# A change to a kernel

A Trainium2 kernel in Tile for eight cores. Each change is traced through the code before it is run; then its result is given, and at the end why.

## The reference

~~~python
import math, functools
import jax, jax.numpy as jnp
from jax import lax
import numpy as np
D_MODEL = 2048
BATCH = 1
SEQ = 256
DEPTH = 2
N_META = 16
N_MIXERS = 2
N_SC_LAYERS = (DEPTH + 1) // 2
N_GDN_LAYERS = DEPTH // 2
SC_WIDTH = 3
GDN_NK = 16
GDN_NV = 32
GDN_DK = 128
GDN_DV = 128
GDN_QK_DIM = GDN_NK * GDN_DK
GDN_V_DIM = GDN_NV * GDN_DV
GDN_CONV_DIM = 2 * GDN_QK_DIM + GDN_V_DIM
GDN_PROJ_DIM = GDN_CONV_DIM + GDN_V_DIM + 2 * GDN_NV
GDN_CONV_WIDTH = 4
CHUNK = 64
D_FF = ((math.ceil(8 * D_MODEL / 3) + 255) // 256) * 256
NORM_EPS = 1e-6
L2_EPS = 1e-6
kernel_name = "hybrid_shortconv_gdn_meta"
def rmsnorm(x, w):
    xf = x.astype(jnp.float32)
    y = xf * lax.rsqrt(jnp.mean(xf * xf, axis=-1, keepdims=True) + NORM_EPS)
    return (y * w.astype(jnp.float32)).astype(x.dtype)
def l2norm(x):
    return x * lax.rsqrt(jnp.sum(x * x, axis=-1, keepdims=True) + L2_EPS)
def causal_depthwise_conv(u, w):
    width = w.shape[0]
    length = u.shape[1]
    up = jnp.pad(u, ((0, 0), (width - 1, 0), (0, 0)))
    return sum(w[j] * up[:, j:j + length] for j in range(width))
def short_conv_mixer(h, w_in, conv_w, w_out):
    b_gate, c_gate, u = jnp.split(h @ w_in, 3, axis=-1)
    y = b_gate * causal_depthwise_conv(c_gate * u, conv_w)
    return y @ w_out
def chunked_gated_delta_rule(q, k, v, g, beta):
    bsz, length, nh, dk = q.shape
    dv = v.shape[-1]
    pad_front = (-N_META) % CHUNK
    pad_back = (-(length + pad_front)) % CHUNK
    n = (length + pad_front + pad_back) // CHUNK
    def prep(t):
        t = jnp.pad(t, [(0, 0), (pad_front, pad_back)] + [(0, 0)] * (t.ndim - 2))
        t = t.reshape((bsz, n, CHUNK) + t.shape[2:])
        return jnp.moveaxis(t, 3, 1)
    q, k, v, g, beta = map(prep, (q, k, v, g, beta))
    q = q * (dk ** -0.5)
    g = jnp.cumsum(g, axis=-1)
    causal = jnp.tril(jnp.ones((CHUNK, CHUNK), dtype=bool))
    strict = jnp.tril(jnp.ones((CHUNK, CHUNK), dtype=bool), k=-1)
    decay = jnp.exp(jnp.where(causal, g[..., :, None] - g[..., None, :], -jnp.inf))
    k_beta = k * beta[..., None]
    v_beta = v * beta[..., None]
    a_mat = jnp.where(strict, jnp.einsum('bhncd,bhnsd->bhncs', k_beta, k) * decay, 0.0)
    eye = jnp.eye(CHUNK, dtype=a_mat.dtype)
    t_mat = lax.linalg.triangular_solve(eye + a_mat, jnp.broadcast_to(eye, a_mat.shape),
                                        left_side=True, lower=True)
    u_c = jnp.einsum('bhncs,bhnsv->bhncv', t_mat, v_beta)
    w_c = jnp.einsum('bhncs,bhnsd->bhncd', t_mat, k_beta * jnp.exp(g)[..., None])
    qk = jnp.einsum('bhncd,bhnsd->bhncs', q, k) * decay
    q_g = q * jnp.exp(g)[..., None]
    k_tail = k * jnp.exp(g[..., -1:] - g)[..., None]
    g_last = jnp.exp(g[..., -1])
    def step(state, inp):
        w_i, u_i, qg_i, qk_i, kt_i, gl_i = inp
        v_new = u_i - jnp.einsum('bhcd,bhdv->bhcv', w_i, state)
        o_i = jnp.einsum('bhcd,bhdv->bhcv', qg_i, state) + jnp.einsum('bhcs,bhsv->bhcv', qk_i, v_new)
        state = state * gl_i[..., None, None] + jnp.einsum('bhcd,bhcv->bhdv', kt_i, v_new)
        return state, o_i
    xs = tuple(jnp.moveaxis(t, 2, 0) for t in (w_c, u_c, q_g, qk, k_tail, g_last))
    s0 = jnp.zeros((bsz, nh, dk, dv), jnp.float32)
    _, o = lax.scan(step, s0, xs)
    o = jnp.transpose(o, (1, 0, 3, 2, 4)).reshape(bsz, n * CHUNK, nh, dv)
    return o[:, pad_front:pad_front + length]
def gated_deltanet_mixer(h, w_in, conv_w, a_log, dt_bias, norm_w, w_out):
    bsz, length, _ = h.shape
    proj = h @ w_in
    qkv, z, b, a = jnp.split(proj, [GDN_CONV_DIM, GDN_CONV_DIM + GDN_V_DIM,
                                    GDN_CONV_DIM + GDN_V_DIM + GDN_NV], axis=-1)
    qkv = jax.nn.silu(causal_depthwise_conv(qkv, conv_w))
    q, k, v = jnp.split(qkv.astype(jnp.float32), [GDN_QK_DIM, 2 * GDN_QK_DIM], axis=-1)
    rep = GDN_NV // GDN_NK
    q = jnp.repeat(l2norm(q.reshape(bsz, length, GDN_NK, GDN_DK)), rep, axis=2)
    k = jnp.repeat(l2norm(k.reshape(bsz, length, GDN_NK, GDN_DK)), rep, axis=2)
    v = v.reshape(bsz, length, GDN_NV, GDN_DV)
    beta = jax.nn.sigmoid(b.astype(jnp.float32))
    g = -jnp.exp(a_log.astype(jnp.float32)) * jax.nn.softplus(
        a.astype(jnp.float32) + dt_bias.astype(jnp.float32))
    o = chunked_gated_delta_rule(q, k, v, g, beta)
    zf = z.astype(jnp.float32).reshape(bsz, length, GDN_NV, GDN_DV)
    o = rmsnorm(o, norm_w) * jax.nn.silu(zf)
    return o.reshape(bsz, length, GDN_V_DIM).astype(h.dtype) @ w_out
def swiglu_ffn(h, w_gate, w_up, w_down):
    return (jax.nn.silu(h @ w_gate) * (h @ w_up)) @ w_down
def setup_float32(seed: int = 0) -> dict:
    key = jax.random.key(0)
    ks = jax.random.split(key, 20)
    f32 = jnp.float32
    def nrm(k, shape, fan_in):
        return jax.random.normal(k, shape, f32) * (fan_in ** -0.5)
    def gain(k, shape):
        return 1.0 + 0.02 * jax.random.normal(k, shape, f32)
    return {
        "x": jax.random.normal(ks[0], (BATCH, SEQ, D_MODEL), f32),
        "meta_tokens": jax.random.normal(ks[1], (N_META, D_MODEL), f32),
        "mixer_norm": gain(ks[2], (DEPTH, D_MODEL)),
        "ffn_norm": gain(ks[3], (DEPTH, D_MODEL)),
        "sc_w_in": nrm(ks[4], (N_SC_LAYERS, D_MODEL, 3 * D_MODEL), D_MODEL),
        "sc_conv_w": nrm(ks[5], (N_SC_LAYERS, SC_WIDTH, D_MODEL), SC_WIDTH),
        "sc_w_out": nrm(ks[6], (N_SC_LAYERS, D_MODEL, D_MODEL), D_MODEL),
        "gdn_w_in": nrm(ks[7], (N_GDN_LAYERS, D_MODEL, GDN_PROJ_DIM), D_MODEL),
        "gdn_conv_w": nrm(ks[8], (N_GDN_LAYERS, GDN_CONV_WIDTH, GDN_CONV_DIM), GDN_CONV_WIDTH),
        "gdn_a_log": jnp.log(jax.random.uniform(ks[9], (N_GDN_LAYERS, GDN_NV), f32, 1.0, 16.0)),
        "gdn_dt_bias": 1.0 + 0.1 * jax.random.normal(ks[10], (N_GDN_LAYERS, GDN_NV), f32),
        "gdn_norm_w": gain(ks[11], (N_GDN_LAYERS, GDN_DV)),
        "gdn_w_out": nrm(ks[12], (N_GDN_LAYERS, GDN_V_DIM, D_MODEL), GDN_V_DIM),
        "ffn_w_gate": nrm(ks[13], (DEPTH, D_MODEL, D_FF), D_MODEL),
        "ffn_w_up": nrm(ks[14], (DEPTH, D_MODEL, D_FF), D_MODEL),
        "ffn_w_down": nrm(ks[15], (DEPTH, D_FF, D_MODEL), D_FF),
        "final_norm": gain(ks[16], (D_MODEL,)),
    }
def reference_float32(x, meta_tokens, mixer_norm, ffn_norm, sc_w_in, sc_conv_w, sc_w_out,
              gdn_w_in, gdn_conv_w, gdn_a_log, gdn_dt_bias, gdn_norm_w, gdn_w_out,
              ffn_w_gate, ffn_w_up, ffn_w_down, final_norm):
    bsz = x.shape[0]
    meta = jnp.broadcast_to(meta_tokens.astype(x.dtype)[None], (bsz, N_META, D_MODEL))
    h = jnp.concatenate([meta, x], axis=1)
    for i in range(DEPTH):
        j = i // N_MIXERS
        hn = rmsnorm(h, mixer_norm[i])
        if i % N_MIXERS == 0:
            h = h + short_conv_mixer(hn, sc_w_in[j], sc_conv_w[j], sc_w_out[j])
        else:
            h = h + gated_deltanet_mixer(hn, gdn_w_in[j], gdn_conv_w[j], gdn_a_log[j],
                                         gdn_dt_bias[j], gdn_norm_w[j], gdn_w_out[j])
        h = h + swiglu_ffn(rmsnorm(h, ffn_norm[i]), ffn_w_gate[i], ffn_w_up[i], ffn_w_down[i])
    return rmsnorm(h, final_norm)[:, N_META:]
_drawn_inputs = setup_float32
def setup_float32(seed=0):
    import zlib
    import numpy as np
    out = dict(_drawn_inputs(seed))
    spreads = {}
    factors = {'ffn_norm': 3.412,
     'gdn_dt_bias': 64.0,
     'gdn_norm_w': 40.046,
     'final_norm': 8.417,
     'gdn_a_log': 8.0}
    for name, (base, spread) in spreads.items():
        noise = np.random.default_rng([zlib.crc32(name.encode()), seed]).standard_normal(out[name].shape)
        drawn = base * np.exp(spread * noise) if base else spread * noise
        out[name] = __import__('jax').numpy.asarray(drawn.astype(out[name].dtype))
    for name, factor in factors.items():
        out[name] = (out[name] * factor).astype(out[name].dtype)
    return out
def setup_inputs():
    return {k: jnp.asarray(v).astype(jnp.bfloat16) for k, v in setup_float32(0).items()}
def reference(**inputs):
    out = reference_float32(**{k: v.astype(jnp.float32) for k, v in inputs.items()})
    return jax.tree.map(lambda v: v.astype(jnp.bfloat16), out)
~~~

## The kernel

This version passes the check below. Parts that the changes do not touch are left out, as marked.

~~~python
import numpy as np
import concourse.bass as bass
from concourse import mybir
BF = mybir.dt.bfloat16
F32 = mybir.dt.float32
AF = mybir.ActivationFunctionType
ALU = mybir.AluOpType
ET = mybir.EngineType
G8 = [list(range(8))]
ALL = ("core_a", "core_b", "hbm")
NT = 272
EPS = 1e-6
RING = 9
JS = {0: (0, 1, 5, 2, 3, 4), 1: (5, 2, 3, 0, 1, 4)}
JD = {0: (0, 1, 2, 3, 5, 4), 1: (2, 3, 0, 1, 5, 4)}
CH = [(0, 16), (16, 128), (144, 128)]
def input_shard_spec():
    return {
        "x": (None, None, ALL),
        "meta_tokens": (None, ALL),
        "mixer_norm": (None, ALL),
        "ffn_norm": (None, ALL),
# ... lines 23 to 32 left out
def _consts():
    import ml_dtypes
    s = np.arange(128)[:, None]
    c = np.arange(128)[None, :]
    blocks = [-1.0 * (s == c), (s <= c), (s > c)]
    for l in range(7):
        b = 1 << l
        blocks.append((s // (2 * b) == c // (2 * b)) & (s // b % 2 == 0) & (c // b % 2 == 1))
    cb = np.concatenate([np.asarray(m, np.float32) for m in blocks], axis=1)
    return cb.astype(ml_dtypes.bfloat16)
def kernel(tc, ins, outs):
    nc = tc.nc
    from contextlib import ExitStack
    es = ExitStack()
    with es:
        _body(tc, nc, ins, outs, es)
def _body(tc, nc, ins, outs, es):
# ... lines 50 to 52 left out
    lp = es.enter_context(tc.sbuf_pool(name="lp", bufs=1))
    pp = es.enter_context(tc.psum_pool(name="pp", bufs=1))
    def acc(name):
        return pp.tile([128, 512], F32, name=name, tag="acc", bufs=4)
    def msc(name, dt=F32):
        return pp.tile([128, 512 if dt == F32 else 1024], dt, name=name, tag="ms", bufs=4)
    mm = nc.tensor.matmul
    seq = {"prev": [], "cur": [], "cls": None}
    def nosync(d, p):
        tc.add_manual_dep(d.ins, p.ins.name, mybir.DependencyInfo(mybir.DependencyClass.NoSync, mybir.DependencyReason.DATA), reason="order")
    def act(cls, out, in_, fn, **kw):
        if cls != seq["cls"]:
            seq["prev"], seq["cur"], seq["cls"] = seq["cur"] or seq["prev"], [], cls
        d = nc.scalar.activation(out, in_, fn, **kw)
        for p in seq["prev"]:
            nosync(d, p)
        seq["cur"].append(d)
        return d
    def slab(tag, name):
        return xp.tile([128, 2176], BF, name=name, tag=tag)
    x, meta = ins["x"], ins["meta_tokens"]
    hraw12 = cp.tile([128, 2, 256], BF, name="hraw12")
    hraw0 = cp.tile([16, 256], BF, name="hraw0")
# ... lines 76 to 81 left out
    idb_t = cp.tile([128, 128], BF, name="idb_t")
    nc.gpsimd.memset(idb_t[:], 1.0)
    nc.gpsimd.affine_select(out=idb_t[:], in_=idb_t[:], pattern=[[-1, 128]], compare_op=ALU.is_equal, fill=0.0, base=0, channel_multiplier=1)
    rows = [lp.tile([4, 128], BF, name="rows_m"), lp.tile([16, 128], BF, name="rows_a"), lp.tile([48, 128], BF, name="rows_b")]
    for t in rows:
        nc.vector.memset(t[:], 0.0)
    R_MN, R_FN, R_SCC, R_GC, R_GN = 0, 4, 8, 14, 46
# ... lines 89 to 93 left out
    cb = cp.tile([128, 10, 128], BF, name="cb")
    ident, nident, tle, mgt = idb_t[:], cb[:, 0], cb[:, 1], cb[:, 2]
    alog = cp.tile([128, 4], BF, name="alog")
    dtb = cp.tile([128, 4], BF, name="dtb")
    fnb = cp.tile([128, 256], BF, name="fnb")
    def row_loads():
        gcw = ins["gdn_conv_w"]
        dl = nc.sync.dma_start
        for r0, k, o in ((0, 2, pid_s * 256), (8, 2, pid_s * 256 + 2048), (16, 4, pid_s * 512 + 4096)):
            dl(out=rows[2][r0:r0 + 4 * k, :], in_=gcw[0, :, bass.ds(o, 128 * k)].rearrange("t (j p) -> t j p", p=128))
        dl(out=rows[2][32:33, :], in_=ins["gdn_norm_w"][:, :])
    def late_loads(after):
        def dl(out, in_):
            d = nc.sync.dma_start(out=out, in_=in_)
            tc.add_manual_dep(d.ins, after.ins.name, mybir.DependencyInfo(mybir.DependencyClass.Sync, mybir.DependencyReason.DATA), reason="throttle")
        dl(out=cb[:], in_=cbt[:, :].rearrange("p (m c) -> p m c", m=10))
        dl(out=alog[:], in_=ins["gdn_a_log"][:, :].broadcast_to([128, 4]))
        dl(out=dtb[:], in_=ins["gdn_dt_bias"][:, :].broadcast_to([128, 4]))
        dl(out=fnb[:], in_=ins["final_norm"][:].rearrange("(o f) -> o f", o=1).broadcast_to([128, 256]))
    eps_t = cp.tile([128, 1], F32, name="eps_t")
    nc.vector.memset(eps_t[:], EPS)
    qeps_t = cp.tile([128, 1], F32, name="qeps_t")
    nc.vector.memset(qeps_t[:], 128.0 * EPS * EPS)
    ones_b = cp.tile([128, 128], BF, name="ones_b")
    nc.vector.memset(ones_b[:], 1.0)
    ones_f = cp.tile([8, 128], F32, name="ones_f")
    nc.vector.memset(ones_f[:], 1.0)
    wrm = cp.tile([128, 1], F32, name="wrm")
    nc.vector.memset(wrm[:], 1.0)
    wrm2 = cp.tile([128, 1], F32, name="wrm2")
    ea = cp.tile([128, 4], F32, name="ea")
    def preload(cls, fn):
        act(cls, wrm2[:], wrm[:], fn)
    preload("rs", AF.Abs_reciprocal_sqrt)
    specs = []
    def add(cols, fn, tag="w4", k=8):
        specs.append((cols, fn, tag, k))
        return len(specs) - 1
    def half(w, col, n, i):
        return lambda t: nc.sync.dma_start(out=t, in_=w[:, bass.ds(col, n)].rearrange("(r i p) c -> p i r c", i=2, p=128)[:, i])
    def half_s(w, c0, n, i):
        return lambda t: nc.sync.dma_start(out=t, in_=w[:, c0:c0 + n].rearrange("(r i p) c -> p i r c", i=2, p=128)[:, i])
    w_in = ins["sc_w_in"][0]
    S_IN = {}
# ... lines 138 to 140 left out
    S_OUT = [add(256, half_s(ins["sc_w_out"][0], 0, 256, i)) for i in range(2)]
    def add_w7(l):
        wg, wu = ins["ffn_w_gate"][l], ins["ffn_w_up"][l]
        def w7(i, q):
            def f(t):
                def src(w, a, b):
                    return w[:, a:b].rearrange("(r i p) c -> p i r c", i=2, p=128)[:, i, 4 * q:4 * q + 4]
                return [nc.sync.dma_start(out=t[:, :, 0:448], in_=src(wg, 256, 704)),
                        nc.sync.dma_start(out=t[:, :, 448:512], in_=src(wu, 640, 704)),
                        nc.sync.dma_start(out=t[:, :, 512:896], in_=src(wu, 256, 640))]
            return f
        gu7 = {}
# ... lines 153 to 156 left out
    def add_ffn(l, gu7=None):
        wg, wu, wd = ins["ffn_w_gate"][l], ins["ffn_w_up"][l], ins["ffn_w_down"][l]
        gu4 = {}
        for i in range(2):
            gu4["g", i] = add(256, half_s(wg, 0, 256, i))
            gu4["u", i] = add(256, half_s(wu, 0, 256, i))
        if gu7 is None:
            gu7 = add_w7(l)
        def dn(j):
            w = wd.rearrange("(r q) c -> q r c", q=704)
            if j < 5:
                return lambda t: nc.sync.dma_start(out=t, in_=w[128 * j:128 * j + 128])
            return lambda t: [nc.sync.dma_start(out=t[64 * q:64 * q + 64, 0:4], in_=w[640:704, 4 * q:4 * q + 4]) for q in range(2)]
# ... lines 170 to 173 left out
    S_BA = add(64, lambda t: nc.sync.dma_start(out=t, in_=w_g[:, 12288:12352].rearrange("(t p) c -> p t c", p=128)), "wba", 16)
    S_K = [add(256, half(w_g, pid_s * 256 + 2048, 256, i)) for i in range(2)]
    S_Z, S_V = [], []
# ... lines 177 to 180 left out
    S_Q = [add(256, half(w_g, pid_s * 256, 256, i)) for i in range(2)]
    w_go = ins["gdn_w_out"][0]
    def gout(c):
        return lambda t: nc.sync.dma_start(out=t, in_=w_go[1024 * c:1024 * (c + 1), :].rearrange("(k p) c -> p k c", p=128))
    S_GO = [add(256, gout(c)) for c in range(4)]
    F1 = add_ffn(1, W7)
    bufs = {"w4": RING, "w7": 4, "wba": 1}
    live = {"w4": 0, "w7": 0, "wba": 0}
# ... lines 189 to 191 left out
    def release(limit, after=None):
        state["limit"], state["after"] = limit, after
        pump()
    def pump(upto=None):
        while state["next"] < min(state["limit"], len(specs)):
            j = state["next"]
            cols, fn, tag, k = specs[j]
            if live[tag] >= bufs[tag]:
                assert upto is None or j > upto, (j, upto, tag)
                break
            t = wp.tile([128, k, cols], BF, name=f"w{j}", tag=tag, bufs=bufs[tag])
            ds = fn(t[:])
            ds = ds if isinstance(ds, list) else [ds]
            assert live[tag] < bufs[tag]
            if state["after"] is not None:
                for d in ds:
                    tc.add_manual_dep(d.ins, state["after"].ins.name, mybir.DependencyInfo(mybir.DependencyClass.Sync, mybir.DependencyReason.DATA), reason="throttle")
                state["after"] = None
            for d, kb in zip(ds, {1: [k * cols // 4], 2: [128, 128], 3: [448, 64, 384]}[len(ds)]):
                lag, tot = 1, kb
                while lag <= len(hist) and tot < (1400 if 3 <= j < 9 else 900):
                    tot += hist[-lag][1]
                    lag += 1
                if len(hist) >= lag:
                    tc.add_manual_dep(d.ins, hist[-lag][0].ins.name, mybir.DependencyInfo(mybir.DependencyClass.Sync, mybir.DependencyReason.DATA), reason="throttle")
# ... lines 217 to 220 left out
    def W(j):
        if j not in wt:
            pump(j)
        return wt[j]
    def free(*js):
        for j in js:
            live[specs[j][2]] -= 1
        pump()
# ... lines 229 to 231 left out
    hres = cp.tile([128, 2, NT], F32, name="hres")
    vec = cp.tile([128, 64], F32, name="vec")
    cdg = cp.tile([128, 38, 128], BF, name="cdg")
    def vectors(t, a, n, k, after=None):
        pv = msc("pv", BF)
        d = nc.tensor.transpose(pv[:, 0:n], t[:], ident[0:n, 0:n])
        if after is not None:
            nosync(d, after)
        nc.vector.tensor_copy(vec[:, a:a + k], pv[:, 0:k])
        if after is not None and n == 48:
            nc.vector.tensor_scalar(vec[:, a:a + 32], vec[:, a:a + 32], 0.5, None, op0=ALU.mult)
    def diags(a, b, after=None):
        d = nc.gpsimd.tensor_tensor(cdg[:, a:b], ident.unsqueeze(1).broadcast_to([128, b - a, 128]),
                                vec[:, R_SCC + a:R_SCC + b].unsqueeze(2).broadcast_to([128, b - a, 128]), ALU.mult)
        if after is not None:
            nosync(d, after)
    vectors(rows[0], 0, 4, 4)
    def rstd_of(ps_ap, n, scale, name):
        r = lp.tile([128, n], F32, name=name, tag="rstd", bufs=2)
        act("rs", r[:], ps_ap, AF.Abs_reciprocal_sqrt, bias=eps_t[:, 0:1], scale=scale)
        return r
    def xg(name, shape, dt=BF):
        return xp.tile(shape, dt, name=name)
    cc1_out = {"x0": slab("e0", "g_x0")[:].rearrange("p (r c) -> p r c", r=8), "x1": slab("e1", "g_x1")[:].rearrange("p (r c) -> p r c", r=8)}
    for nm in ["y0", "y1", "h10", "h11", "a0", "a1", "a2", "a3", "a4", "a5"]:
        cc1_out[nm] = slab("g_" + nm, "g_" + nm)[:].rearrange("p (r c) -> p r c", r=8)
    for nm in ["s0", "s1", "s2"]:
        cc1_out[nm] = xp.tile([8, NT], F32, name="g_" + nm, tag="g_" + nm)[:]
    cc1_names = list(cc1_out) + ["h20", "h21"]
    cc1_shared = list(cc1_out.values())
    cc1_out["h20"], cc1_out["h21"] = cc1_out["y0"], cc1_out["y1"]
    def send(cc, d, nm, src, m=128):
        dst = d[nm]
        k = list(d).index(nm)
        if len(dst.shape) == 2:
            inc = cc.remote_dma_broadcast_einops(dst[:], src, remote_sem=cc.sems[k], repeat="R p f -> S (R p) f")
        elif len(dst.shape) == 4:
            inc = cc.remote_dma_broadcast_einops(dst[:], src, remote_sem=cc.sems[k], repeat="R p a f -> S p R a f")
        else:
            inc = cc.remote_dma_broadcast_einops(dst[0:m], src, remote_sem=cc.sems[k], repeat="R p f -> S p R f")
        cc.wait_inc(cc.sems[k], inc, acquire=[dst[:] if len(dst.shape) == 2 else dst[0:m]])
    sqd = []
    def warm(k, after):
        wps = acc("warm")
        for q in range(k):
            d = mm(wps[:], lhsT=ones_b[:], rhs=cdg[:, 0:4], start=True, stop=True)
            if q == 0:
                nosync(d, after)
    def h_out(cc, d, ps, i, n, wcol, names, stat_ps, o=0, first=False, defer=None):
        hs = hres[:, i, o:o + n]
        if first:
            nc.vector.tensor_copy(hs, ps)
        else:
            nc.vector.tensor_tensor(hs, ps, hs, ALU.add)
        src = ps if first else hs
        hw = lp.tile([128, n], BF, name="hw", tag="hw", bufs=4)
        last_hw[0] = nc.scalar.activation(hw[:], src, AF.Copy, scale=vec[:, wcol + i:wcol + i + 1])
        if names[i] is not None:
            send(cc, d, names[i], hw[:])
        sq = lp.tile([128, n], BF, name="sq", tag="sq", bufs=2)
        sqd.append(nc.scalar.activation(sq[:], src, AF.Square))
        def stat():
            return mm(stat_ps[0:1, 0:n], lhsT=ones_b[:, 0:1], rhs=sq[:], start=(i == 0), stop=(i == 1))
        if defer is None:
            stat()
        else:
            defer.append(stat)
        return hw
    def stat_out(cc, d, nm, stat_ps, n):
        st = lp.tile([1, n], F32, name="st", tag="st", bufs=2)
        c = nc.vector.tensor_copy(st[:], stat_ps[0:1, 0:n])
        send(cc, d, nm, st[:])
        return c
    last_stat = [None]
    last_ac = [None]
    last_hw = [None]
    def stat_in(d, nm, n, name):
        ps = msc("pstat")
        d = mm(ps[:, 0:n], lhsT=ones_f[:], rhs=d[nm][:], start=True, stop=True)
        last_stat[0] = d
        return rstd_of(ps[:, 0:n], n, 1.0 / 2048, name)
    def glu(g_ps, u_ps, rs, n, pa, shift=0):
        m = pa
        gs = lp.tile([128, n], BF, name="gs", tag="gs", bufs=2)
        d = nc.vector.tensor_tensor(gs[0:m], g_ps, rs[0:m], ALU.mult)
        if last_ac[0] is not None:
            nosync(d, last_ac[0])
        us = lp.tile([128, n], BF, name="us", tag="us", bufs=2)
        nosync(nc.vector.tensor_tensor(us[0:m], u_ps, rs[0:m], ALU.mult), d)
        sl = lp.tile([128, n], BF, name="sl", tag="sl", bufs=2)
        act("silu", sl[0:m], gs[0:m], AF.Silu)
        ac = lp.tile([128, n], BF, name="ac", tag="ac", bufs=3)
        last_ac[0] = nc.vector.tensor_tensor(ac[0:m], sl[0:m], us[0:m], ALU.mult)
        return ac
    def gu_w(F, j):
        gu4, gu7, _ = F
        if j < 2:
            return (lambda i, r: W(gu4["g", i])[:, r, 128 * j:128 * j + 128],
                    lambda i, r: W(gu4["u", i])[:, r, 128 * j:128 * j + 128])
        if j < 5:
            a = 128 * (j - 2)
            return (lambda i, r: W(gu7[i, r // 4])[:, r % 4, a:a + 128],
                    lambda i, r: W(gu7[i, r // 4])[:, r % 4, 512 + a:512 + a + 128])
        return (lambda i, r: W(gu7[i, r // 4])[:, r % 4, 384:512],)
    last_gu = [None]
    def ffn_gu(F, cc, d, hn, rs, n, names, last=True, hook=None):
        gu4, gu7, _ = F
        for j in JS[F is F1]:
            ws = gu_w(F, j)
            pss = [acc("gu") for _ in ws]
            for w, ps in zip(ws, pss):
                for i in range(2):
                    for r in range(8):
                        last_gu[0] = mm(ps[:, 0:n], lhsT=w(i, r), rhs=hn[i][:, r, 0:n], start=(i == 0 and r == 0), stop=(i == 1 and r == 7))
            if hook is not None and j == JS[F is F1][0]:
                hook(last_gu[0])
            if j < 5:
                ac = glu(pss[0][:, 0:n], pss[1][:, 0:n], rs, n, 128)
                send(cc, d, names[j], ac[:])
            else:
                ac = glu(pss[0][0:64, 0:n], pss[0][64:128, 0:n], rs, n, 64)
                send(cc, d, names[j], ac[0:64], 64)
                nc.scalar.dma_start(out=d[names[j]][64:128, 0:4], in_=d[names[j]][0:64, 4:8])
            if last and j == 1:
                free(*gu4.values())
            if last and j == 4:
                free(*gu7.values())
    with tc.collective(replica_groups=G8, shared_outs=cc1_shared, sems=len(cc1_out)) as cc:
        stp = msc("stp")
        for i in range(2):
            pt = pp.tile([128, 1024], BF, name="pt", tag="acc", bufs=4)
            for n in range(3):
                o, m = CH[n]
                nc.tensor.transpose(pt[:, o:o + m], hraw[n][0:m, i * 128:(i + 1) * 128], ident[0:m, 0:m])
            h_out(cc, cc1_out, pt[:, 0:NT], i, NT, R_MN, ["x0", "x1"], stp, first=True)
        stat_out(cc, cc1_out, "s0", stp, NT)
        vectors(rows[1], 4, 16, 10)
        diags(0, 6)
        rs0 = stat_in(cc1_out, "s0", NT, "rs0")
        rsq = lp.tile([128, NT], F32, name="rsq", tag="cv", bufs=2)
# ... lines 372 to 374 left out
        for wi in (1, 2, 0):
            for i in range(2):
                ps = acc(f"sc{wi}") if wi else msc("sc0")
                for ii in range(2):
                    for r in range(8):
                        lastmm = mm(ps[:, 0:NT], lhsT=W(S_IN[wi, ii])[:, r, 128 * i:128 * i + 128], rhs=xT[ii][:, r, :],
                                    start=(ii == 0 and r == 0), stop=(ii == 1 and r == 7))
                        if wi == 2 and i == 0 and ii == 0 and r == 0:
                            nosync(lastmm, last_stat[0])
                pss[wi, i] = ps
                if i == 1:
                    free(S_IN[wi, 0], S_IN[wi, 1])
                if wi == 1:
                    cs = lp.tile([128, NT], BF, name="cs", tag="gs", bufs=2)
                    nc.vector.tensor_tensor(cs[:], ps[:, 0:NT], rsq[:], ALU.mult)
                    cus[i] = cs
                elif wi == 2:
                    cu = lp.tile([128, NT + 2], BF, name="cu", tag="cu", bufs=2)
# ... lines 393 to 397 left out
                    ts[i] = lp.tile([128, NT], BF, name="tcv", tag="bs", bufs=2)
                    nc.vector.tensor_tensor(ts[i][:], cv[:, 0:NT], rs0[:], ALU.mult)
                else:
                    y = lp.tile([128, NT], BF, name="y", tag="ac", bufs=3)
                    yop = nc.vector.tensor_tensor(y[:], ps[:, 0:NT], ts[i][:], ALU.mult)
                    send(cc, cc1_out, f"y{i}", y[:])
        release(F0[1][0, 1], yop)
        yg = [cc1_out["y0"], cc1_out["y1"]]
        pm = [acc("so0"), acc("so1")]
        for ii in range(2):
            for m in range(2):
                for r in range(8):
                    d = mm(pm[m][:, 0:NT], lhsT=W(S_OUT[ii])[:, r, 128 * m:128 * m + 128], rhs=yg[ii][:, r, :],
                           start=(ii == 0 and r == 0), stop=(ii == 1 and r == 7))
                    if ii == 0 and r == 0:
                        nosync(d, lastmm)
                    if ii == 0 and m == 0 and r == 7:
                        vectors(rows[2], 14, 48, 48, after=d)
# ... lines 416 to 420 left out
        for m in range(2):
            h_out(cc, cc1_out, pm[m][:, 0:NT], m, NT, R_FN, ["h10", "h11"], stp)
        st1 = stat_out(cc, cc1_out, "s1", stp, NT)
        release(S_K[0], st1)
        late_loads(st1)
# ... lines 426 to 428 left out
        rs1 = stat_in(cc1_out, "s1", NT, "rs1")
        ffn_gu(F0, cc, cc1_out, hn, rs1, NT, [f"a{j}" for j in range(6)])
        release(S_V[0][0], last_ac[0])
        preload("rs", AF.Abs_reciprocal_sqrt)
        pm = [acc("dn0"), acc("dn1")]
# ... lines 434 to 450 left out
    def four(tag, name):
        return slab(tag, name)[:, 0:2048].rearrange("p (l h c) -> p l h c", l=4, h=4)
# ... lines 453 to 455 left out
    x0t = lp.tile([16, 4, 4, 16], BF, name="x0t")
    uv0 = lp.tile([16, 2, 4, 16], BF, name="uv0")
    XM = {0: [x0t[:, l] for l in range(4)], 1: [xmt[l // 4][:, l % 4] for l in range(7)], 2: [xmt[2 + l // 4][:, l % 4] for l in range(7)]}
    U = {0: uv0[:, 0]}
    V = {0: uv0[:, 1], 1: nvt[:, 0], 2: nvt[:, 1]}
    NB = {0: None, 1: nvt[:, 2], 2: nvt[:, 3]}
    nb0 = lp.tile([16, 4, 16], BF, name="nb0")
# ... lines 463 to 474 left out
    rtok = lp.tile([128, 3], F32, name="rtok")
# ... lines 476 to 478 left out
    def proj(sts, col, name, o=0):
        ps = acc(name)
        for ii in range(2):
            for r in range(8):
                mm(ps[:, 0:NT - o], lhsT=W(sts[ii])[:, r, col:col + 128], rhs=hn[ii][:, r, o:NT], start=(ii == 0 and r == 0), stop=(ii == 1 and r == 7))
        return ps
    pdt = [lp.tile([128, NT + 3], BF, name=f"pd{q}") for q in range(3)]
# ... lines 486 to 488 left out
    def silu_half(out, u, n, cls="exp"):
        th = lp.tile([128, NT], F32, name="th", tag="cv", bufs=2)[:, 0:n]
        act(cls, th, u, AF.Tanh)
        nc.vector.scalar_tensor_tensor(out, th, 1.0, u, ALU.add, ALU.mult)
    def conv_silu(ps, r0, st, out, gate=None):
        pd = pdt[pdc[0] % 3]
        pdc[0] += 1
        d = nc.vector.tensor_tensor(pd[:, 3:], ps[:, 0:NT], rs2[:], ALU.mult)
        if gate is not None:
            nosync(d, gate)
        cv = acc("cvp")
        for t in range(4):
            mm(cv[:, 0:NT], lhsT=cdg[:, r0 - R_SCC + st * t], rhs=pd[:, t:NT + t], start=(t == 0), stop=(t == 3))
        silu_half(out, cv[:, 0:NT], NT)
    kT = lp.tile([128, 2, NT], BF, name="kT")
    qT = lp.tile([128, 2, NT], BF, name="qT")
    vT = lp.tile([128, 4, NT], BF, name="vT")
    zT = lp.tile([128, 4, 256], BF, name="zT")
    bat = lp.tile([128, 3, 2, 4], F32, name="bat")
# ... lines 508 to 517 left out
    ut = wp.tile([128, 16, 64], BF, name="ut", tag="wba", bufs=1)
# ... lines 519 to 523 left out
    sa = lp.tile([128, 3, 4], F32, name="sa")
    nc.vector.tensor_tensor(sa[:], ba_, dtb[:].unsqueeze(1).broadcast_to([128, 3, 4]), ALU.add)
    sn = lp.tile([128, 3, 4], F32, name="sn")
# ... lines 527 to 532 left out
    beta = lp.tile([128, 3, 4], F32, name="beta")
    act("exp", beta[:], bb, AF.Tanh, scale=0.5)
    nc.vector.tensor_scalar(beta[:], beta[:], 1.0, 0.5, op0=ALU.add, op1=ALU.mult)
    nbeta = lp.tile([128, 3, 4], F32, name="nbeta")
    nc.vector.tensor_scalar(nbeta[:], beta[:], -1.0, None, op0=ALU.mult)
    gt = lp.tile([128, 3, 4], F32, name="gt")
    nc.vector.scalar_tensor_tensor(gt[:], sn[:], -1.0, ea[:].unsqueeze(1).broadcast_to([128, 3, 4]), ALU.mult, ALU.mult)
    ghi = lp.tile([128, 3, 4], BF, name="ghi")
    nc.vector.tensor_copy(ghi[:], gt[:])
    glo = lp.tile([128, 3, 4], BF, name="glo")
    nc.vector.tensor_tensor(glo[:], gt[:], ghi[:], ALU.subtract)
    DT, EGB = {}, {}
    for n, (o, m) in enumerate(CH):
# ... lines 546 to 553 left out
        ps = msc("pd")
# ... lines 555 to 557 left out
        DT[n] = lp.tile([128, 4, 128], BF, name=f"dt{n}")
        act("exp", DT[n][0:m, :, 0:m], pv_[0:m, :, 0:m], AF.Exp)
        if n > 0:
# ... lines 561 to 563 left out
            EGB[n] = lp.tile([128, 4, 128], BF, name=f"egb{n}")
            act("exp", EGB[n][:], ps2[:].rearrange("p (h c) -> p h c", h=4), AF.Exp)
    for h in range(2):
        sq = lp.tile([128, NT], BF, name="sq2", tag="sq", bufs=2)
        nc.vector.tensor_tensor(sq[:], kT[:, h], kT[:, h], ALU.mult)
        ps = msc("pn")
        mm(ps[:, 0:NT], lhsT=ones_b[:], rhs=sq[:], start=True, stop=True)
        r = rstd_of(ps[:, 0:NT], NT, 1.0, "rl2")
        nc.vector.tensor_tensor(kT[:, h], kT[:, h], r[:], ALU.mult)
    preload("exp", AF.Tanh)
    def heads(t):
        return t.rearrange("p (a b) c -> p a b c", a=2)
    def v4(ps):
        return ps[:].rearrange("p (h c) -> p h c", h=4)
# ... lines 578 to 580 left out
    bl0 = lp.tile([16, 4, 4, 16], BF, name="bl0")
    BL = {0: [bl0[:, l] for l in range(4)]}
    for n in (1, 2):
        BL[n] = [bsl[n][l // 4][:, l % 4] for l in range(7)]
    def mask_b(n, l, eng):
        m = CH[n][1]
        return eng.tensor_tensor(BL[n][l], NB[n], cb[0:m, 3 + l, 0:m].unsqueeze(1).broadcast_to([m, 4, m]), ALU.mult)
    ps = msc("pkk0")
    for h in range(2):
        mm(ps[0:16, 16 * h:16 * h + 16], lhsT=kT[:, h, 0:16], rhs=kT[:, h, 0:16], start=True, stop=True)
    nc.vector.tensor_tensor(heads(NB[0]), ps[0:16, 0:32].rearrange("p (a c) -> p a c", a=2).unsqueeze(2).broadcast_to([16, 2, 2, 16]),
                            heads(DT[0][0:16, :, 0:16]), ALU.mult)
# ... lines 593 to 596 left out
    for n in (1, 2):
        o, m = CH[n]
        ps = msc("pkk")
        for h in range(2):
            mm(ps[0:m, 128 * h:128 * h + m], lhsT=kT[:, h, o:o + m], rhs=kT[:, h, o:o + m], start=True, stop=True)
        nc.vector.tensor_tensor(heads(NB[n]), ps[:, 0:256].rearrange("p (a c) -> p a c", a=2).unsqueeze(2).broadcast_to([128, 2, 2, 128]),
                                heads(dtb4[:, n - 1]), ALU.mult)
# ... lines 604 to 607 left out
    for l in range(1, 7):
        for n in (1, 2):
            mbd = mask_b(n, l, nc.vector if l < 2 else nc.gpsimd)
    def cols(t, l, bit):
        return t.rearrange("p h (g two b) -> p h g two b", two=2, b=1 << l)[:, :, :, bit]
    def hcols(t, l, bit):
        return t.rearrange("p (g two b) -> p g two b", two=2, b=1 << l)[:, :, bit]
    def pv3(t, m, l, k):
        return t[0:m, k * 2 * m:(k + 1) * 2 * m].rearrange("p (h g b) -> p h g b", h=4, b=1 << l)
    def level(l, ns, pool):
        lastl = {n: (2 << l) >= CH[n][1] for n in ns}
        pa = {n: pool(n) for n in ns}
        for n in ns:
            m = CH[n][1]
            for h in range(4):
                mm(pv3(pa[n], m, l, 0)[:, h], lhsT=BL[n][l][:, h, :], rhs=hcols(V[n][:, h], l, 0), start=True, stop=True)
        for n in ns:
            nc.scalar.activation(cols(XM[n][l], l, 0), pv3(pa[n], CH[n][1], l, 0), AF.Copy)
        for n in ns:
            m, vc = CH[n][1], cols(V[n], l, 0)
            if l == 0:
                nc.vector.tensor_tensor(vc, vc, cols(XM[n][l], l, 0), ALU.add)
            elif not lastl[n]:
                for h in range(4):
                    mm(pv3(pa[n], m, l, 1)[:, h], lhsT=U[n][:, h], rhs=hcols(XM[n][l][:, h], l, 0), start=True, stop=True)
        for n in ns:
            if l > 0 and not lastl[n]:
                vc = cols(V[n], l, 0)
                nc.vector.tensor_tensor(vc, vc, pv3(pa[n], CH[n][1], l, 1), ALU.add)
        for n in ns:
            m, uc = CH[n][1], cols(U[n], l, 1)
            if n == 0:
                for h in range(4):
                    mm(pv3(pa[n], m, l, 2)[:, h], lhsT=XM[n][l][:, h], rhs=hcols(U[n][:, h], l, 1), start=True, stop=True)
                nc.vector.tensor_tensor(uc, uc, pv3(pa[n], m, l, 2), ALU.add)
                continue
            pu = msc("pu")
            for h in range(4):
                mm(pv3(pu, m, l, 0)[:, h], lhsT=ident[0:m, 0:m], rhs=hcols(U[n][:, h], l, 1), start=True, stop=False)
                mm(pv3(pu, m, l, 0)[:, h], lhsT=XM[n][l][:, h], rhs=hcols(U[n][:, h], l, 1), start=False, stop=True)
            nc.scalar.activation(uc, pv3(pu, m, l, 0), AF.Copy)
    for l in range(7):
# ... lines 650 to 652 left out
    def zproj(h):
        ps = proj(S_Z[h // 2], 128 * (h % 2), "pz", 16)
        zs = zT[:, h]
        nosync(nc.vector.scalar_tensor_tensor(zs, ps[:, 0:256], 0.5, rs2[:, 16:NT], ALU.mult, ALU.mult), gate)
        silu_half(zs, zs, 256)
        if h % 2:
            free(*S_Z[h // 2])
    QKT, KTL, VTOK, QG, KG = {}, {}, {}, {}, {}
# ... lines 661 to 668 left out
    for n, (o, m) in enumerate(CH):
        pt = msc("ptv", BF)
        for h in range(4):
            nc.tensor.transpose(pt[0:m, 128 * h:128 * h + 128], vT[:, h, o:o + m], ident)
        VTOK[n] = lp.tile([128, 4, 128], BF, name=f"vtok{n}")
        nc.scalar.activation(VTOK[n][0:m], pt[0:m, 0:512].rearrange("p (h c) -> p h c", h=4), AF.Copy)
        if n < 2:
            pt = msc("ptk", BF)
            for h in range(2):
                nc.tensor.transpose(pt[0:m, 128 * h:128 * h + 128], kT[:, h, o:o + m], ident)
            wk = lp.tile([128, 4], F32, name=f"wk{n}")
            nc.vector.tensor_tensor(wk[0:m], DT[n][0:m, :, m - 1], (beta if n == 0 else nbeta)[0:m, n], ALU.mult)
            KTL[n] = lp.tile([128, 4, 128], BF, name=f"ktl{n}")
            nc.vector.tensor_tensor(heads(KTL[n][0:m]),
                                    pt[0:m, 0:256].rearrange("p (a c) -> p a c", a=2).unsqueeze(2).broadcast_to([m, 2, 2, 128]),
                                    heads(wk[0:m].unsqueeze(2)).broadcast_to([m, 2, 2, 128]), ALU.mult)
        if n > 0:
            KG[n] = lp.tile([128, 4, 128], BF, name=f"kg{n}")
            nosync(nc.gpsimd.tensor_tensor(heads(KG[n][:]), kT[:, :, o:o + m].unsqueeze(2).broadcast_to([128, 2, 2, 128]), heads(EGB[n][:]), ALU.mult), mbd)
            nc.gpsimd.tensor_tensor(DT[n][:], dtb4[:, n - 1], tle.unsqueeze(1).broadcast_to([128, 4, 128]), ALU.mult)
    cc2_out = {}
    sl2 = {}
    def view(tag, q, r, c):
        if tag not in sl2:
            sl2[tag] = slab(tag, "t_" + tag)
        return sl2[tag][:, q * 1024:q * 1024 + r * c].rearrange("p (r c) -> p r c", r=r)
    for hf in range(2):
        for a in range(2):
            cc2_out[f"o{hf}{a}"] = view([["g_h10", "g_h11"], ["g_a0", "g_a1"]][hf][a], 0, 16, 128).rearrange("p (r a) c -> p r a c", a=2)
        for i in range(2):
            cc2_out[f"h{hf}{i}"] = view(f"e{hf}", i, 8, 128)
        cc2_out[f"s{hf}"] = xp.tile([8, 128], F32, name=f"g_s{hf}", tag=f"g_s3{hf}")[:]
        for j in range(6):
            cc2_out[f"a{hf}{j}"] = view([["g_a2", "g_a3", "e2"], ["g_a4", "g_a5", "e3"]][hf][j // 2], j % 2, 8, 128)
    cc2_shared = [t[:] for t in cc2_out.values()]
    cc2_out["f00"] = view("g_h10", 0, 8, 258)
    cc2_out["f10"] = view("g_h11", 0, 8, 130)
    cc2_out["f11"] = sl2["g_h11"][:, 1040:2080].rearrange("p (r c) -> p r c", r=8)
    def split_copy(dst, src):
        nc.scalar.activation(dst[:, 0:2], src[:, 0:2], AF.Copy)
        nc.vector.tensor_copy(dst[:, 2:4], src[:, 2:4])
    with tc.collective(replica_groups=G8, shared_outs=cc2_shared, sems=len(cc2_out)) as cc:
        st = {"S": None}
        SS, VN = {0: None}, {}
        def scan(n):
            S = st["S"]
            o, m = CH[n]
            if S is None:
                R = VTOK[n]
            else:
                ps = msc("pks")
                for h in range(4):
                    mm(v4(ps)[:, h], lhsT=nident, rhs=VTOK[n][:, h], start=True, stop=False)
                    mm(v4(ps)[:, h], lhsT=KG[n][:, h], rhs=S[:, h], start=False, stop=True)
                R = lp.tile([128, 4, 128], BF, name=f"R{n}", tag="R", bufs=2)
                split_copy(R, v4(ps))
            ps = msc("pvn")
            for h in range(4):
                mm(v4(ps)[0:m, h], lhsT=U[n][0:m, h, 0:m], rhs=R[0:m, h], start=True, stop=True)
            vn = lp.tile([128, 4, 128], BF, name=f"vn{n}", tag="vn", bufs=3)
            split_copy(vn[0:m], v4(ps)[0:m])
            Sn = None
            if n < 2:
                ps = msc("psn")
                if S is not None:
                    Sg = lp.tile([128, 4, 128], BF, name="Sg")
                    nc.gpsimd.tensor_tensor(Sg[:], S[:], EGB[n][:, :, m - 1:m].broadcast_to([128, 4, 128]), ALU.mult)
                for h in range(4):
                    if S is not None:
                        mm(v4(ps)[:, h], lhsT=ident, rhs=Sg[:, h], start=True, stop=False)
                    mm(v4(ps)[:, h], lhsT=KTL[n][0:m, h], rhs=vn[0:m, h], start=(S is None), stop=True)
                Sn = lp.tile([128, 4, 128], BF, name=f"S{n}")
                split_copy(Sn, v4(ps))
            SS[n + 1], VN[n] = Sn, vn
            st["S"] = Sn
        def o_out(n):
            S, vn = SS[n], VN[n]
            for a in range(2):
                c0 = 128 * (n - 1)
                po = msc("po")
                pov = po[:, 0:256].rearrange("p (h c) -> p h c", h=2)
                for hh in range(2):
                    h = 2 * a + hh
                    mm(pov[:, hh], lhsT=S[:, h], rhs=QG[n][:, h], start=True, stop=False)
                    mm(pov[:, hh], lhsT=vn[:, h], rhs=QKT[n][:, h], start=False, stop=True)
                sq = lp.tile([128, 2, 128], BF, name="osq", tag="osq", bufs=2)
                nc.scalar.activation(sq[:], pov, AF.Square)
                zo = lp.tile([128, 2, 128], BF, name="on", tag="on", bufs=2)
                nc.vector.scalar_tensor_tensor(zo[:], zT[:, 2 * a:2 * a + 2, c0:c0 + 128], vec[:, R_GN:R_GN + 1], pov, ALU.mult, ALU.mult)
                pq = msc("pon")
                mm(pq[:, 0:256], lhsT=ones_b[:], rhs=q2[:, a, c0:c0 + 128].unsqueeze(1).broadcast_to([128, 2, 128]), start=True, stop=False)
                d = mm(pq[:, 0:256], lhsT=ones_b[:], rhs=sq[:], start=False, stop=True)
                warm(2, d)
                ro = lp.tile([128, 2, 128], F32, name="oro", tag="oro", bufs=2)
                act("rs1", ro[:], pq[:, 0:256].rearrange("p (h c) -> p h c", h=2), AF.Abs_reciprocal_sqrt, bias=qeps_t[:, 0:1], scale=1.0 / 128)
                of = lp.tile([128, 272], BF, name="of", tag="hw", bufs=4)[:, 0:256].rearrange("p (h c) -> p h c", h=2)
                nc.vector.tensor_tensor(of, zo[:], ro[:], ALU.mult)
                send(cc, cc2_out, f"o{n - 1}{a}", of)
        scan(0)
        scan(1)
        q2 = lp.tile([128, 2, 256], BF, name="q2")
        for n in (1, 2):
            QKT[n] = lp.tile([128, 4, 128], BF, name=f"qkt{n}")
            QG[n] = lp.tile([128, 4, 128], BF, name=f"qg{n}")
        for h in range(2):
            conv_silu(proj(S_Q, 128 * h, "pq"), R_GC + h, 2, qT[:, h])
            for n in (1, 2):
                o, m = CH[n]
                hs = slice(2 * h, 2 * h + 2)
                ps = msc("pqk")
                mm(ps[:, 0:m], lhsT=kT[:, h, o:o + m], rhs=qT[:, h, o:o + m], start=True, stop=True)
                (nc.vector if n == 1 else nc.gpsimd).tensor_tensor(QG[n][:, hs], qT[:, h, o:o + m].unsqueeze(1).broadcast_to([128, 2, 128]), EGB[n][:, hs], ALU.mult)
                nc.vector.tensor_tensor(QKT[n][:, hs], ps[:, 0:m].unsqueeze(1).broadcast_to([m, 2, m]), DT[n][:, hs], ALU.mult)
            nc.scalar.activation(q2[:, h], qT[:, h, 16:NT], AF.Square, scale=0.128)
            if h == 0:
                scan(2)
# ... lines 785 to 789 left out
        def stats(hf, after):
            for f in defer:
                nosync(f(), after)
            del defer[:]
            stat_out(cc, cc2_out, f"s{hf}", stps[hf], 128)
        stps = {}
        for hf in range(2):
            o = CH[hf + 1][0]
            og = [cc2_out[f"o{hf}{a}"] for a in range(2)]
            stps[hf] = msc("stp")
            for m in range(2):
                ps = acc("go")
                for a in range(2):
                    for r in range(8):
                        for j in (2 * a, 2 * a + 1):
                            kt = 4 * r + j
                            d = mm(ps[:, 0:128], lhsT=W(S_GO[kt // 8])[:, kt % 8, 128 * m:128 * m + 128], rhs=og[a][:, r, j % 2, :],
                                   start=(kt == 0), stop=(kt == 31))
                    if hf == 1 and m == 0 and a == 0:
                        stats(0, d)
                h_out(cc, cc2_out, ps[:, 0:128], m, 128, R_FN + 2, [f"h{hf}0", f"h{hf}1"], stps[hf], o=o, defer=defer)
        free(*S_GO)
        rs3 = {}
        for hf in range(2):
            hn1 = [cc2_out[f"h{hf}0"], cc2_out[f"h{hf}1"]]
            if hf == 0:
                rs3[0] = stat_in(cc2_out, "s0", 128, "rs30")
            else:
                rs3[1] = stat_in(cc2_out, "s1", 128, "rs31")
            ffn_gu(F1, cc, cc2_out, hn1, rs3[hf], 128, [f"a{hf}{j}" for j in range(6)], last=(hf == 1),
                   hook=(lambda d: stats(1, d)) if hf == 0 else None)
        preload("rs", AF.Abs_reciprocal_sqrt)
        for hf in range(2):
            o = CH[hf + 1][0]
            hb = lp.tile([128, 2, 128], BF, name=f"hb{hf}", tag="hb", bufs=2)
            nc.vector.tensor_copy(hb[:], hres[:, :, o:o + 128])
            parts = [(0, 256)] if hf == 0 else [(0, 128), (128, 128)]
            for c, (c0, cn) in enumerate(parts):
                ps = acc("fin")
                for i in range(2):
                    if c0 <= 128 * i < c0 + cn:
                        mm(ps[:, 128 * i - c0:128 * i - c0 + 128], lhsT=hb[:, i], rhs=ident, start=(128 * i == c0), stop=False, skip_group_check=True)
                for j in JD[1]:
                    for r in range(8 if j < 5 else 4):
                        mm(ps[:, 0:cn], lhsT=cc2_out[f"a{hf}{j}"][:, r, :], rhs=W(F1[2][j])[:, r, c0:c0 + cn],
                           start=False, stop=(j == JD[1][-1] and r == 7), skip_group_check=True)
                ft = lp.tile([128, cn + 2], BF, name="ft", tag=f"ft{cn}", bufs=len(parts))
                fs = lp.tile([128, 1], F32, name=f"fs{hf}{c}")
                jk = lp.tile([128, 256], BF, name="jk", tag="jk", bufs=1)
                nc.scalar.activation(jk[:, 0:cn], ps[:, 0:cn], AF.Square, accum_out=fs[:])
                nc.vector.tensor_tensor(ft[:, 0:cn], ps[:, 0:cn], fnb[:, c0:c0 + cn], ALU.mult)
                nc.vector.tensor_copy(ft[:, cn:cn + 1], fs[:])
                nc.vector.tensor_tensor(ft[:, cn + 1:cn + 2], fs[:], ft[:, cn:cn + 1], ALU.subtract)
                send(cc, cc2_out, f"f{hf}{c}", ft[:])
            tot = lp.tile([128, 1], F32, name=f"tot{hf}")
            for c, (c0, cn) in enumerate(parts):
                t = tot if c == 0 else lp.tile([128, 1], F32, name="totb")
                nc.vector.reduce_sum(t[:], cc2_out[f"f{hf}{c}"][:, :, cn:cn + 2], axis=mybir.AxisListType.XY)
            if len(parts) > 1:
                nc.vector.tensor_tensor(tot[:], tot[:], t[:], ALU.add)
            rf = lp.tile([128, 1], F32, name=f"rf{hf}")
            act("rs", rf[:], tot[:], AF.Abs_reciprocal_sqrt, bias=eps_t[:, 0:1], scale=1.0 / 2048)
            ot = slab(f"g_y{hf}", f"ot{hf}")[:, 0:2048].rearrange("p (r c) -> p r c", r=8)
            R1 = 6
            for c, (c0, cn) in enumerate(parts):
                fg = cc2_out[f"f{hf}{c}"]
                nc.vector.tensor_scalar(ot[:, 0:R1, c0:c0 + cn], fg[:, 0:R1, 0:cn], rf[:, 0:1], None, op0=ALU.mult)
                nc.scalar.activation(ot[:, R1:8, c0:c0 + cn], fg[:, R1:8, 0:cn], AF.Copy, scale=rf[:, 0:1])
            rows_o = outs[0][0, 128 * hf:128 * hf + 128, :]
            nc.sync.dma_start(out=rows_o[:, 0:256 * R1], in_=ot[:, 0:R1].rearrange("p r c -> p (r c)"))
            nc.scalar.dma_start(out=rows_o[:, 256 * R1:2048], in_=ot[:, R1:8].rearrange("p r c -> p (r c)"))
~~~

## The check

Each version is built for the chip and then run in the instruction-level simulator with its race detector on. The run must end, and the outputs must be finite and agree with the reference within bounds. A version can fail by a data race, a semaphore race, a deadlock, NaN or inf, wrong values, a read of memory that it has not written, or a refusal by the build. The simulator fills memory that was never written with NaN and refuses most reads of bytes that still belong to an earlier tile. Tile gives a tile its slot at its first write; tiles of one tag take their slots in the order in which the code first writes them, while other ready work may be reordered; a deadlock over slots is found when the kernel is built. The race detector takes semaphore waits and drains, with what follows from them, as order. Queue order serves between TensorE's matmuls and transposes, except in the row-tile case below; on another engine it does not order a compute instruction's write after an earlier compute instruction's read, whatever the distance. It also counts as data races, when nothing orders them, two engines on one PSUM bank and 32-partition quadrant, reads included; two matmuls from different row tiles of one tiling mode into one bank and quadrant; and two Pool instructions in which different Q7 cores both read or both write the same 16 partitions, the cores being counted from each operand's start partition. A wait on an engine's compute instruction covers its earlier compute instructions. Most reads of SBUF or PSUM bytes last written under another tensor's name are refused, padding included.

## Change 1, to the kernel above

~~~diff
--- before.py
+++ after.py
@@ -702,8 +702,8 @@
             cc2_out[f"a{hf}{j}"] = view([["g_a2", "g_a3", "e2"], ["g_a4", "g_a5", "e3"]][hf][j // 2], j % 2, 8, 128)
     cc2_shared = [t[:] for t in cc2_out.values()]
     cc2_out["f00"] = view("g_h10", 0, 8, 258)
-    cc2_out["f10"] = view("g_h11", 0, 8, 130)
-    cc2_out["f11"] = sl2["g_h11"][:, 1040:2080].rearrange("p (r c) -> p r c", r=8)
+    cc2_out["f10"] = view("g_h11", 0, 8, 194)
+    cc2_out["f11"] = sl2["g_h11"][:, 1552:2080].rearrange("p (r c) -> p r c", r=8)
     def split_copy(dst, src):
         nc.scalar.activation(dst[:, 0:2], src[:, 0:2], AF.Copy)
         nc.vector.tensor_copy(dst[:, 2:4], src[:, 2:4])
@@ -819,32 +819,34 @@
             ffn_gu(F1, cc, cc2_out, hn1, rs3[hf], 128, [f"a{hf}{j}" for j in range(6)], last=(hf == 1),
                    hook=(lambda d: stats(1, d)) if hf == 0 else None)
         preload("rs", AF.Abs_reciprocal_sqrt)
+        lastf = None
         for hf in range(2):
             o = CH[hf + 1][0]
             hb = lp.tile([128, 2, 128], BF, name=f"hb{hf}", tag="hb", bufs=2)
             nc.vector.tensor_copy(hb[:], hres[:, :, o:o + 128])
-            parts = [(0, 256)] if hf == 0 else [(0, 128), (128, 128)]
+            parts = [(0, 256)] if hf == 0 else [(0, 192), (192, 64)]
             for c, (c0, cn) in enumerate(parts):
                 ps = acc("fin")
                 for i in range(2):
-                    if c0 <= 128 * i < c0 + cn:
-                        mm(ps[:, 128 * i - c0:128 * i - c0 + 128], lhsT=hb[:, i], rhs=ident, start=(128 * i == c0), stop=False, skip_group_check=True)
+                    lo, hi = max(c0, 128 * i), min(c0 + cn, 128 * i + 128)
+                    if lo < hi:
+                        d = mm(ps[:, lo - c0:hi - c0], lhsT=hb[:, i], rhs=ident[:, lo - 128 * i:hi - 128 * i], start=(lo == c0), stop=False, skip_group_check=True)
+                        if lastf is not None:
+                            nosync(d, lastf)
                 for j in JD[1]:
                     for r in range(8 if j < 5 else 4):
-                        mm(ps[:, 0:cn], lhsT=cc2_out[f"a{hf}{j}"][:, r, :], rhs=W(F1[2][j])[:, r, c0:c0 + cn],
+                        d = mm(ps[:, 0:cn], lhsT=cc2_out[f"a{hf}{j}"][:, r, :], rhs=W(F1[2][j])[:, r, c0:c0 + cn],
                            start=False, stop=(j == JD[1][-1] and r == 7), skip_group_check=True)
                 ft = lp.tile([128, cn + 2], BF, name="ft", tag=f"ft{cn}", bufs=len(parts))
-                fs = lp.tile([128, 1], F32, name=f"fs{hf}{c}")
+                lastf = d
                 jk = lp.tile([128, 256], BF, name="jk", tag="jk", bufs=1)
-                nc.scalar.activation(jk[:, 0:cn], ps[:, 0:cn], AF.Square, accum_out=fs[:])
-                nc.vector.tensor_tensor(ft[:, 0:cn], ps[:, 0:cn], fnb[:, c0:c0 + cn], ALU.mult)
-                nc.vector.tensor_copy(ft[:, cn:cn + 1], fs[:])
-                nc.vector.tensor_tensor(ft[:, cn + 1:cn + 2], fs[:], ft[:, cn:cn + 1], ALU.subtract)
+                nc.scalar.activation(jk[:, 0:cn], ps[:, 0:cn], AF.Square, accum_out=ft[:, cn:cn + 2].bitcast(F32))
+                nosync(nc.vector.tensor_tensor(ft[:, 0:cn], ps[:, 0:cn], fnb[:, c0:c0 + cn], ALU.mult), last_ac[0])
                 send(cc, cc2_out, f"f{hf}{c}", ft[:])
             tot = lp.tile([128, 1], F32, name=f"tot{hf}")
             for c, (c0, cn) in enumerate(parts):
                 t = tot if c == 0 else lp.tile([128, 1], F32, name="totb")
-                nc.vector.reduce_sum(t[:], cc2_out[f"f{hf}{c}"][:, :, cn:cn + 2], axis=mybir.AxisListType.XY)
+                nc.vector.reduce_sum(t[:], cc2_out[f"f{hf}{c}"][:, :, cn:cn + 2].bitcast(F32), axis=mybir.AxisListType.XY)
             if len(parts) > 1:
                 nc.vector.tensor_tensor(tot[:], tot[:], t[:], ALU.add)
             rf = lp.tile([128, 1], F32, name=f"rf{hf}")
~~~

### Trace

1. Hunks in the diff's order.
 - Hunk 1: `f10` becomes `view("g_h11", 0, 8, 194)` and `f11` becomes columns 1552:2080 of the same slab.
 - Hunk 2a: `lastf = None`. Half 1's parts go from (0,128),(128,128) to (0,192),(192,64).
 - Hunk 2b: the identity matmuls use clipped ranges `lo, hi`, and an order edge to `lastf` is added. The down matmuls keep `d`, and `lastf = d` follows them.
 - Hunk 2c: `fs` and the bf16 hi/lo pair of VectorE ops are removed. ScalarE's `accum_out` goes straight to `ft[:, cn:cn + 2].bitcast(F32)`.
 - Hunk 2d: the multiply into `ft` gets an order edge to `last_ac[0]`.
 - Hunk 2e: `reduce_sum` reads the pair as one F32. The `ft` tags become ft256, ft192 and ft64.

2. Slab layout. The view takes `q * 1024:q * 1024 + r * c`, which is 0:1552 with 8*194 = 1552. The other piece is 2080-1552 = 528 = 8*66, and 66 = 64+2. The two regions meet without overlap and end at 2080, inside 2176. Their union, 0:2080, is the same as before (1040+1040). `send` requires dst `[128, 8, f]` and src `[128, f]`. The tile is `cn + 2` wide, 194 and 66, so both match.

3. Could a remote write of `f10` hit bytes that a peer still reads? `g_h11` holds `o01`, columns 0:2048, read by the `go` matmuls of half 0. A core sends `f10` only after its `fin` matmuls have read `a1j` from every core. Each peer's `a1j` needs the half-1 residual slices from all cores, and every core's half-1 `go` matmuls follow those of half 0 on TensorE, where matmuls start and complete in program order if the emitted order keeps the code's. The explicit ordering is `wait_inc` with `acquire=[dst]`. The new `f10` also covers 1040:1552, which used to be `f11`'s and was sent after the same kind of matmul group. The first group still reads all the `a1j` tiles, so the condition is no weaker.

4. Identity matmuls by hand.
 - Half 0, c0=0, cn=256: i=0 gives 0:128 with start true; i=1 gives 128:256 with `ident[:, 0:128]` and start false.
 - Half 1, part 0, c0=0, cn=192: i=0 gives 0:128 with start; i=1 has lo=128, hi=192, so output 128:192 with `ident[:, 0:64]` and start false.
 - Half 1, part 1, c0=192: i=0 has lo=192, hi=128 and is skipped. i=1 has lo=192, hi=256, so output 0:64 with `ident[:, 64:128]`, and lo==c0 gives start.

 Each group has exactly one start.

5. Are columns 128:192 seeded correctly by a matmul without start? The Trainium skill's PSUM page says a `first_mm` matmul clears the written bits of the whole bank on the quadrants it touches, and a later one overwrites where the bit is clear. All 128 partitions are written, so the second identity matmul overwrites and the down matmuls then add. This needs the started matmul first. Both write one tile in one bank on TensorE, in program order. The added edges point only to the previous group's last matmul and reverse nothing.

6. Down matmuls: `W(F1[2][j])[:, r, c0:c0 + cn]` slices 0:192, then 192:256, of a 256-column weight. Stop falls at j=4, r=7 (`JD[1][-1]` is 4). For j=5 there are four r values. After the loops `d` is that last matmul, so `lastf` is right. `d` is a local whose other uses are lambda parameters or earlier ones, so no closure picks up the new value.

7. Could the new edges close a cycle? The chain is fin00 → fin10 → fin11 on TensorE, in code order. The edge on `ft` for half 0 waits for the last GLU multiply of half 1. That multiply needs its gate/up matmuls, whose `acc` tiles come before any `fin` tile, so no `fin` slot has to be released for it. The three `fin` tiles use four slots in ring order; fin00 at most waits for a gate/up slot that the GLU reads release. Peers' `a0j` and `a1j` are sent before and without any `fin` result. `last_ac[0]` is a VectorE instruction, as is the multiply, so the edge is between neighbours on one queue. No cycle forms.

8. Is the F32 view of a bf16 tile aligned? Offsets in `ft` are 256, 192 and 64 elements, or 512, 384 and 128 bytes: all multiples of 4. On the receiving side the row pitches are 516, 388 and 132 bytes, the `f11` base is 3104 bytes and the slab row is 4352: all divisible by 4. The last dim is two adjacent bf16 elements, which become one F32, giving `[128, 8, 1]` for an XY reduce. SBUF operands of ScalarE and VectorE may be fp32 at 4-byte alignment.

9. Does every byte of `ft` get written before the send? Columns 0:cn come from VectorE and cn:cn+2 from the accumulator output, 4 bytes. They are disjoint, both are in tile `ft`, and `send` reads `ft[:]`, so it depends on both. The two engines read `ps` in one bank, as two accesses to one tile that Tile orders by bank. The removed VectorE copy and subtract were the only readers of `fs`, so no reader is left behind.

10. Values: previously a bf16 hi plus lo was summed. Now the exact fp32 bits travel in a bf16-typed broadcast with src and dst of one dtype, so nothing is converted. Could the low half, read as bf16, look like NaN? About one mantissa in 128 has such bits. A plain copy moves bytes, and no compute instruction reads those two columns as bf16: the output multiplies take `0:cn` only. Whether a checker tests DMA data for finiteness is not stated, so that stays a residual risk. `tot` adds part 0 and `totb`, and 192+64 columns times 8 ranks gives 2048.

11. Space and output. `ft128` with 2 × 260 bytes goes away, and 2 × 388 plus 2 × 132 arrive, less three `fs` tiles: growth of roughly half a KiB. The total cannot be formed from the printed lines. Output slices `c0:c0 + cn` cover 0:192 and 192:256 in `ot`, complete.

12. Weighing. No certain fault appeared. The riskiest new access is the F32 accumulator written through a bitcast into `ft` and read back from `f10`/`f11`. It is closed by the even widths 194, 66 and 258 with the even base 1552, and by `send(..., ft[:])` depending on the whole tile. Lesser doubts are a finiteness test over the raw halves in the broadcast, and space. The forecast is a pass.

Verdict before the run: it passes the check (chance of passing: 80 in 100).

### Result

The version produced NaN or inf.

~~~text
concourse.bass_interp.WorkerFailure: Worker process crashed during simulation: 2 (exit code 1), 7 (exit code 1)
Worker 2 raised bass_rust.NonfiniteError: ft_2701 has 1 nan elements, 0.0030281007751937986%
(The other workers' errors are in this exception's `raised`, and on stderr.)
~~~

## Trying a fix

Steps 10 and 12 raised it as a residual risk: `ft_2701` has one NaN in 128 × 258 = 33024 elements, 0.003028%, so half 0's broadcast reads a raw fp32 low half as bf16. `send` must move the `f` tiles as F32 pairs, whose high halves are finite; that keeps the direct `accum_out`.

~~~diff
--- before.py
+++ after.py
@@ -263,4 +263,6 @@
     def send(cc, d, nm, src, m=128):
         dst = d[nm]
+        if nm[0] == "f":
+            dst, src = dst.bitcast(F32), src.bitcast(F32)
         k = list(d).index(nm)
         if len(dst.shape) == 2:
~~~

Widths 258, 194 and 66 become 129, 97 and 33 F32 elements, and base 1552 becomes 776, so every view divides evenly. A pair's exponent comes from its finite second bf16, and the last element is the finite sum. Bytes, slots and semaphore counts stay. The risk is that the broadcast or its acquire treats a reinterpreted slab differently, or that the first error hid a later race. A pass is more likely than not. Chance of passing: 80 in 100.

The patched version passed the check.

The run confirms that the finiteness fault is gone once `send` moves the three `f` broadcasts as F32. The patched version was not run on a chip. The patch sends the same bytes as before, so it quiets the check and corrects no value. It adds no order and gives up no part of the change. The test `nm[0] == "f"` catches only `f00`, `f10` and `f11` among the printed sends, and no other printed place needs mending.

## Why change 1 failed

The check fails a version by NaN or inf, apart from its demand on the outputs, so it also covers intermediate tensors, a plain send's source included. The low half of a fp32 is arbitrary mantissa bits. As bf16 it is non-finite when its eight exponent bits are all ones, about once in 256 values. Before the change, `tensor_copy` and `subtract` left two genuine bf16 numbers there.

On a chip nothing would be harmed and only the checker objects: source and destination share a dtype, the DMA page of the Trainium skill gives memcpy as the default operation, and `reduce_sum` reads the pair as F32.

The trace in hindsight. Step 10 reached the place and let it go. It called a finiteness test over DMA data "not stated", though the check's list of failures names NaN or inf apart from its demand for finite outputs.

The step's rate was also off, and it was never multiplied out. Eight bits must all be ones for a non-finite value, which is 1 in 256, not 1 in 128. One core sends 128 sums for half 0 and 256 for half 1's two parts, 384 in all, or 3072 over eight cores: about twelve expected hits. With a test over the broadcast's source, failure was near certain, so 80 for a pass was far too high.

Step 12 named the right access, the F32 accumulator written into `ft`, but called it closed by even widths and the dependency on `ft[:]`. Neither says anything about the dtype in which the tile is read. Step 9 checked the removed `tensor_copy` and `subtract` only for leftover readers of `fs`. The layout, start-flag and alignment counts in steps 2, 4 and 8 hold.

To carry over. When a change stores fp32 bits in a tile declared bf16, check every access that takes those bytes as bf16, plain sends included, and multiply the 1 in 256 chance of a non-finite low half by the number of values.
